# A change to a kernel

A Trainium2 kernel in raw Bass. Each change is traced through the code before it is run; then its result is given, and at the end why.

## The inputs

From the reference program:

~~~python
D_MODEL = 1024
BATCH = 1
SEQ = 256
DEPTH = 2
DEC_BATCH = 8
DEC_SEQ = 4
PAST_LEN = 256
PAGE_SIZE = 128
NSA_HEADS = 8
NSA_KV_HEADS = 2
NSA_GROUP = NSA_HEADS // NSA_KV_HEADS
HEAD_DIM = 64
NSA_WIDTH = NSA_HEADS * HEAD_DIM
KV_WIDTH = NSA_KV_HEADS * HEAD_DIM
CMP_BLOCK = 32
CMP_STRIDE = 16
CMP_HIDDEN = 128
SEL_BLOCK = 64
SEL_TOP_N = 16
SEL_FORCE = 1e4
WINDOW = 512
WIN_Q_BLOCK = 128
SEL_Q_BLOCK = 64
REL_BUCKETS = 32
REL_MAX_DIST = 128
M_HEADS = 4
M_HEAD_DIM = 128
M_WIDTH = M_HEADS * M_HEAD_DIM
CONV_W = 4
M_CHUNK = 64
D_FF = 2816
N_EXPERTS = 8
TOP_K = 2
MOE_BLOCK = 128
EPS = 1e-6
IN_WIDTHS = (NSA_WIDTH, KV_WIDTH, KV_WIDTH, KV_WIDTH, KV_WIDTH, KV_WIDTH, KV_WIDTH, 3 * NSA_HEADS, M_WIDTH, M_WIDTH, 2 * M_HEADS, D_MODEL, D_MODEL)
IN_COLS = NSA_WIDTH + 6 * KV_WIDTH + 3 * NSA_HEADS + 2 * M_WIDTH + 2 * M_HEADS + 2 * D_MODEL
kernel_name = 'nsa_mlstm_gated_hybrid_step'
~~~

The reference program's inputs, by name, type and shape:

~~~text
x_prompt: float32 [1, 256, 1024]
x_sample: float32 [8, 4, 1024]
cache_cmp_kv: float32 [2, 20, 128, 2, 2, 64]
cache_slc_kv: float32 [2, 20, 128, 2, 2, 64]
cache_win_kv: float32 [2, 8, 256, 2, 2, 64]
state_mlstm_C: float32 [2, 8, 4, 128, 128]
state_mlstm_n: float32 [2, 8, 4, 128]
state_mlstm_m: float32 [2, 8, 4]
state_mlstm_conv: float32 [2, 8, 3, 512]
page_table: int32 [8, 2]
rel_bias_table: float32 [32, 8]
norm_mix: float32 [2, 1024]
norm_ffn: float32 [2, 1024]
norm_final: float32 [1024]
w_in: float32 [2, 1024, 4384]
cmp_pe: float32 [2, 2, 32, 64]
cmp_w1: float32 [2, 2, 32, 64, 128]
cmp_w2: float32 [2, 2, 128, 64]
m_conv_w: float32 [2, 4, 512]
m_conv_b: float32 [2, 512]
m_qkv: float32 [2, 3, 4, 128, 128]
m_gate_bias: float32 [2, 2, 4]
m_norm: float32 [2, 512]
w_up_a: float32 [2, 512, 1024]
w_up_b: float32 [2, 512, 1024]
w_out: float32 [2, 1024, 1024]
ffn_w1: float32 [1, 1024, 2816]
ffn_w3: float32 [1, 1024, 2816]
ffn_w2: float32 [1, 2816, 1024]
moe_router: float32 [1, 1024, 8]
moe_w1: float32 [1, 8, 1024, 2816]
moe_w3: float32 [1, 8, 1024, 2816]
moe_w2: float32 [1, 8, 2816, 1024]
~~~

## The kernel

This version passes the check below. Parts that the changes do not touch are left out, as marked.

~~~python
from contextlib import ExitStack
import numpy as np
import concourse.bass as bass
from concourse import mybir
ALU = mybir.AluOpType
ACT = mybir.ActivationFunctionType
F32 = mybir.dt.float32
I32 = mybir.dt.int32
F32R = mybir.dt.float32r
AX = mybir.AxisListType
P = 128
D = 1024
KD = D // P
# ... lines 14 to 16 left out
N = T + NS
# ... lines 18 to 47 left out
def constants():
# ... lines 49 to 59 left out
    put("ones", np.ones((P, P)))
# ... lines 61 to 65 left out
    start = np.ones(N)
# ... lines 67 to 71 left out
    put("cvalid", np.stack([r >= 31, np.ones(P)], axis=1))
# ... lines 73 to 79 left out
    put("valid", np.stack([np.ones(P), np.ones(P), r < NS], axis=1))
# ... lines 81 to 121 left out
    def __init__(self, sem, per, first=0, n=None):
        self.sem, self.per, self.first, self.n = sem, per, first, per if n is None else n
    def at(self, l, k=None):
        return l * self.per + self.first + (self.n if k is None else k)
# ... lines 126 to 128 left out
def build(nc, a, outs):
    with ExitStack() as ctx:
# ... lines 131 to 140 left out
        def take(n, at=None):
# ... lines 142 to 153 left out
        hT = take(KD * N).rearrange("p (k n) -> p k n", k=KD)
# ... lines 155 to 182 left out
        xsq = take(KD * N, X_at + 2316).rearrange("p (k n) -> p k n", k=KD)
# ... lines 184 to 249 left out
        at = [RAW_AT]
# ... lines 251 to 264 left out
        at = [RAW_AT]
# ... lines 266 to 274 left out
        yg = [t.rearrange("p k n -> p (k n)")[:, 0:2 * D].rearrange("p (r c) -> p r c", r=2) for t in (hT, xT, hT)]
# ... lines 276 to 287 left out
        sq_out = [t.rearrange("p k n -> p (k n)")[:, 0:D] for t in (hT, xT)]
# ... lines 289 to 298 left out
        destf, gate2 = (rtake(6).rearrange("p (m r) -> p m r", m=3) for _ in range(2))
        nbB = rtake(P)
        gmx, gsum, fss, frs, rsd = (rtake(3) for _ in range(5))
        fsq = rtake(6).rearrange("p (m i) -> p m i", m=3)
        rel, gother = rtake(6), rtake(6)
        nbase, warm = rtake(1), rtake(1)
        Gl, Gr = (xin[:, i * 3 * P:(i + 1) * 3 * P].rearrange("p (m s) -> p m s", m=3) for i in range(2))
        GlT = rtake(N)
        cnt, nblk, estart, eend, nb2 = (rtake(1) for _ in range(5))
        ge1, ge2, Mw, off = (rtake(NITEM) for _ in range(4))
        desti = nc.alloc_sbuf_tensor_at("slots", [P, 6], I32, offset=BASE + 4 * TOT + 128)
        cvec = small[:, 0:2]
        nm = small[:, 2:6].rearrange("p (i r) -> p i r", i=2)
        sums = small[:, 6:10].rearrange("p (i r) -> p i r", i=2)
        gg = small[:, 10:14].rearrange("p (i r) -> p i r", i=2)
        cmx = small[:, 14:22]
        csm = small[:, 22:30]
        m0c = small[:, 30:38]
        snm = small[:, 38:41]
        ssm = small[:, 41:44]
        sgg = small[:, 44:47]
        dn = small[:, 48:51]
        dn2 = small[:, 52:55]
        dn3 = small[:, 56:59]
        mout = small[:, 60:69]
        warm_m = small[:, 69:70]
        gns = take(72).rearrange("p (m c) -> p m c", m=3)
        router = take(KD * NE).rearrange("p (k e) -> p k e", k=KD)
        ps = ctx.enter_context(nc.psum_tensor("ps", [P, 8, 512], F32))
        scr = nc.dram_tensor("bias_scratch", (H, WB), F32)
        gscr = nc.dram_tensor("gate_scratch", (2, NS, 24), F32)
        scr, gscr = scr.ap(), gscr.ap()
        xd = nc.dram_tensor("token_slots", (NITEM * P, D), F32).ap()
        def ev(name, per=1):
            return Event(ctx.enter_context(nc.semaphore(name)), per)
        wl = [ev(f"weights_in_{s}", 10) for s in range(3)]
        s_setup, w8_st, hank = ev("setup_in", 16 * 14).steps(80, 16, 128)
        s_xin = ev("x_in")
        y_st = ev("y_st", 16 * 3)
        pt_in, st_cmp = ev("pages_in"), ev("st_cmp", 16)
# ... lines 339 to 345 stand in the diff
        xg_ev, q_ev, kv_ev, u_ev, cst_ev, uc_d, if_ev, qz_ev = ev("mixer_vector", 26).steps(8, 4, 6, 4, 1, 1, 1, 1)
        cv_ev, gs_ev, o_ev, uc_a, ct_a, kt_ev, lf_a, lf_a2, row_a, hid_ev, kc_a = ev("mixer_scalar", 19).steps(
            1, 1, 4, 1, 5, 1, 1, 1, 1, 2, 1)
        lf_d, ct_d, lf_d2, row_d, c_ev, mqk_ev, hidr_ev, kc_d = ev("compress_vector", 19).steps(1, 4, 1, 1, 2, 8, 1, 1)
        cs_pe, cx_d, cx_a, cx_n, cx_t, pct_ev = (ev("cs_pe", 2), ev("cx_sub", 2), ev("cx_exp", 2), ev("cx_norm", 2),
                                                 ev("cx_tr", 2), ev("pct_ev", 2))
        s_pe, sa_ev, nm_ev, ex_ev, p_ev, t_pe, pt_ev, pv_pe, on_ev = (
            ev("scores_pe", 16), ev("scores_taken", 16), ev("rowmax", 16), ev("probs", 16), ev("probs_gated", 16),
            ev("probsT_pe", 16), ev("probsT_ev", 16), ev("pv_pe", 16), ev("on_ev", 2))
        sw_in = ev("past_in", 28 * 16)
        skt_pe, skt_a, skt_d = ev("skt_pe", 8), ev("skt_evA", 4), ev("skt_evD", 4)
        ss_pe, sadd, snm_ev, sex_ev, sps_ev, st_pe, spt_ev, spv_pe, son_ev = (
            ev("s_scores_pe", 2), ev("s_taken", 2), ev("s_max", 2), ev("s_probs", 2), ev("s_gated", 2),
            ev("s_probsT", 2), ev("s_probsT_ev", 2), ev("s_pv_pe", 2), ev("s_on_ev", 2))
        gsS_st, gsS_in = ev("sample_gates", 32).steps(16, 16)
        m0_in, c0_in, n0_in = ev("m0_in", 16), ev("c0_in", 16), ev("n0_in", 16)
        rt_pe, vt_pe = ev("mlstm_in_tensor", 7).steps(1, 6)
        rt_ev, wcb_ev, vt_ev = ev("mlstm_in_scalar", 5).steps(1, 1, 3)
        ktk_ev = ev("ktok_ev", 3)
        mz_ev = ev("mqz_ev")
        mb_pe, md_ev, me_ev, ma_ev, num_pe, mh_ev = (ev("mb_pe", 4), ev("md_ev", 4), ev("me_ev", 4), ev("ma_ev", 4),
                                                    ev("num_pe", 4), ev("mh_ev", 4))
        cp_pe, om_pe, no_pe = ev("mlstm_out_tensor", 6).steps(1, 4, 1)
        var2_ev, hn_ev, om_ev = ev("mlstm_out_vector", 9).steps(1, 4, 4)
        cp_ev, ms_ev, sd2_ev, no_ev = ev("mlstm_out_scalar", 4).steps(1, 1, 1, 1)
        cn_pe, cn_ev = ev("state_tensor", 4), ev("state_vector", 4)
        vz_ev, cs_ev = ev("vz_ev", 4), ev("c0_scaled", 4)
        gt_pe, gt_ev = ev("channel_gate_pe", 16), ev("channel_gate_ev", 16)
        fa_pe, f_pe, wo_pe = ev("merge_tensor", 24).steps(8, 8, 8)
        fa_ev, f_ev, wo_ev = ev("merge_vector", 24).steps(8, 8, 8)
        st_kv, st_state = ev("st_kv", 16 * 12), ev("st_state", 16 * 8)
        st_win = ev("st_win", 16)
        ff_pe, ff_a, ff_sil, ff_m, ff_h, ff_g = (ev("ff_pe", 22), ev("ff_scaled", 22), ev("ff_silu", 22), ev("ff_mult", 22), ev("ff_high", 22),
                                           ev("ff_low", 22))
        f_in = [ev(f"ffn_in_{i}") for i in range(NFRAW)]
        f_hi, f_lo, hh_ev, hl_ev = ev("ffn_unit_high", 34), ev("ffn_unit_low", 34), ev("rows_high_ev", KD), ev("rows_low_ev", KD)
        fy_pe, fy_ev = ev("fy_pe", 16), ev("fy_ev", 8)
        def fy_at(d):
            return fy_pe.at(0, 4 * (d // 2) + 3 + d % 2)
        def ffn_used(u):
            if u < 22:
                return ff_pe.sem, ff_pe.at(0, 2 * (u // 2) + 2)
            d, part = (u - 22) // 3, (u - 22) % 3
            return fy_pe.sem, fy_pe.at(0, 4 * d + (1, 2, 4)[part])
# ... lines 390 to 412 left out
        ident, ones, rev = c("ident"), c("ones"), c("rev")
# ... lines 414 to 441 left out
        def _(sp):
# ... lines 443 to 464 left out
            def mixer_chunk(l, j):
# ... lines 466 to 469 left out
                if j in cols:
# ... lines 471 to 475 left out
                    elif j == 4:
# ... lines 477 to 481 left out
                elif j == 5:
                    put(s, split(pslot(s, 32, P), a["cmp_w1"][l].rearrange("v (j p) e -> p (v j) e", p=P), (0, 11, 22, 32)))
                elif j == 6:
# ... lines 485 to 487 left out
            def half_chunk(l, name):
# ... lines 489 to 497 left out
                elif kind == "G":
# ... lines 499 to 511 left out
            for l in range(2):
# ... lines 513 to 528 left out
                if l == 0:
# ... lines 530 to 532 left out
                    for u in range(34):
# ... lines 534 to 536 left out
                        elif u == 3:
                            sp.wait_ge(wo_pe.sem, wo_pe.at(0, 4))
                        elif u >= NFRAW:
# ... lines 540 to 544 left out
                        else:
                            (d, part) = ((u - 22) // 3, (u - 22) % 3)
                            f0, f1 = FPART[part], FPART[part + 1]
# ... lines 548 to 575 left out
                    unit(0, "A", 0, 3, 3)
                    sp.wait_ge(st_kv.sem, st_kv.at(1))
                    sp.wait_ge(st_state.sem, st_state.at(1))
                    wf = a["vecs"][V_FFN + 8:V_FFN + 9, :]
                    sp.dma_start(wffn, bass.AP(wf.tensor, wf.offset, [[0, P], [1, D]])).then_inc(wf_in.sem, 16)
                    sp.wait_ge(wo_pe.sem, wo_pe.at(1, 4))
                    unit(0, "A", 0, 2, 2)
                    sp.wait_ge(wo_pe.sem, wo_pe.at(1, 6))
                    unit(0, "A", 1, 0, 4)
                    sp.wait_ge(wo_pe.sem, wo_pe.at(1, 8))
                    unit(0, "A", 1, 1, 5)
                    gf = a["vecs"][V_FIN:V_FIN + 1, :]
                    sp.dma_start(gfin, bass.AP(gf.tensor, gf.offset, [[0, P], [1, D]])).then_inc(gf_in.sem, 16)
                    sp.wait_ge(items.sem, items.at(0))
                    n1 = sp.value_load(itemi[0:1, NITEM + 1:NITEM + 2], min_val=1, max_val=NITEM - 1)
                    with sp.Fori(0, n1) as w:
                        e0 = sp.value_load(itemi[0:1, bass.ds(w, 1)], min_val=0, max_val=NE - 1)
                        e1 = sp.value_load(itemi[0:1, bass.ds(w + 1, 1)], min_val=0, max_val=NE - 1)
                        for i in range(NB_U):
                            u = i + AHEAD
                            kind, ch, j = BODY[u % NB_U]
                            sp.wait_ge(used.sem, NB_U * w + u + 7)
                            sp.sem_inc(asked.sem, 1)
                            unit(e1 if (kind, ch) == ("A", 0) or u >= NB_U else e0, kind, ch, j, (LEAD + u) % NRAW)
                    e0 = sp.value_load(itemi[0:1, bass.ds(n1, 1)], min_val=0, max_val=NE - 1)
                    for u in range(AHEAD, len(LAST)):
                        kind, ch, j = LAST[u]
                        sp.wait_ge(used.sem, NB_U * n1 + u + 7)
                        sp.sem_inc(asked.sem, 1)
                        unit(e0, kind, ch, j, (LEAD + u) % NRAW)
            for m in range(2):
                sp.wait_ge(fo_d.sem, fo_d.at(0, m + 1))
                sp.dma_start(outs["y_p"][0, m * P:m * P + P, :], xo[:, m, :]).then_inc(y_st.sem, 16)
            sp.wait_ge(fo_d.sem, fo_d.at(0, 3))
            sp.dma_start(outs["y_s"].rearrange("b t c -> (b t) c"), xo[0:NS, 2, :]).then_inc(y_st.sem, 16)
            sp.wait_ge(y_st.sem, y_st.at(0))
        @block.tensor
        def _(pe):
            def mm(out, lhsT, rhs, start=True, stop=True):
                return nc.tensor.matmul(out, lhsT, rhs, start=start, stop=stop)
# ... lines 616 to 628 stand in the diff
            m.then_inc(w8_pe.sem, 1)
            tr(ps[:, 2, 0:P], vrow[:, 0:P])
            tr(ps[:, 2, P:P + 24], vrow[0:24, P:2 * P]).then_inc(vt_pe0.sem, 1)
            pe.wait_ge(w8_ev.sem, w8_ev.at(0))
            rs = c("rowsel").rearrange("p (t r) -> p t r", t=TS)
            for t in range(TS):
                mm(ps[:, 3, 0:PAST], rs[0:H, t, :], w8[0:H, 3 - t:3 - t + PAST], t == 0, t == TS - 1)
            for t in range(TS):
                new = w8[0:H, DIM0 - t:DIM0 - t + TS]
                new = bass.AP(new.tensor, new.offset, [new.ap[0], [0, NB], [1, TS]])
                mm(ps[:, 3, PAST:N], rs[0:H, t, :], new, t == 0, t == TS - 1)
            for t in range(TS):
                m = mm(ps[:, 3, N:N + NC_BLK], rs[0:H, t, :], w8[0:H, 34 - t:34 - t + 16 * 14 + 1:16], t == 0, t == TS - 1)
            m.then_inc(bp1_pe.sem, 1)
            pe.wait_ge(s_xin.sem, s_xin.at(0, 80))
            for k in range(KD):
                if k >= 4:
                    pe.wait_ge(xt_ev.sem, xt_ev.at(0, k - 3))
                b = 4 + k % 4
                for m in range(3):
                    i = tr(ps[:, b, m * P:m * P + ROWS[m]], xtok[0:ROWS[m], m, k * P:k * P + P])
                i.then_inc(xt_pe.sem, 1)
            pe.wait_ge(hank.sem, hank.at(0))
            pe.wait_ge(xt_ev.sem, xt_ev.at(0, 8))
            for i in range(4):
                m = mm(ps[:, 4 + i, :], rev, Lh[:, 2 * i:2 * i + 2, 0:T])
            m.then_inc(bp1_pe.sem, 1)
            pe.wait_ge(bp_ev.sem, bp_ev.at(0, 1))
            for q in range(hq):
                m = mm(ps[:, 3, 256 * q:256 * q + 120], rev, Lh[:, :, 159 - P * q:159 - P * q + 225:16])
            m.then_inc(bp1_pe.sem, 1)
            for l in range(2):
                if l == 0:
                    pe.wait_ge(bp_ev.sem, bp_ev.at(0))
                    pe.wait_ge(vt_ev0.sem, vt_ev0.at(0))
                else:
                    pe.wait_ge(fy_ev.sem, fy_ev.at(0))
# ... lines 666 to 677 stand in the diff
                    m = tr(ps[:, 7, h * 24:h * 24 + 24], cvp[0:24, h * P:h * P + P])
                m.then_inc(cv_pe.sem, 1)
                for f in range(2):
                    pe.wait_ge(wl[(1 + f) % 3].sem, mixer_in(l, 1 + f))
                    w = pslot(1 + f, KD, KV_HALF)
                    for m in range(3):
                        b = (4 + 3 * f + m) % 8
                        if b < 2:
                            pe.wait_ge(q_ev.sem, q_ev.at(l, b + 1))
                        elif b == 7:
                            pe.wait_ge(cv_ev.sem, cv_ev.at(l))
                        for k in range(KD):
                            if f == 0 and m == 0:
                                pe.wait_ge(h_ev.sem, h_ev.at(2 * l, k + 1))
                            i = mm(ps[0:ROWS[m], b, 0:KV_HALF], hT[:, k, m * P:m * P + ROWS[m]], w[:, k, :], k == 0, k == KD - 1)
                        i.then_inc(kv_pe.sem, 1)
                pe.wait_ge(wl[0].sem, mixer_in(l, 3))
                w = pslot(0, KD, 512)
                for h in range(MH):
                    if h < 2:
                        pe.wait_ge(q_ev.sem, q_ev.at(l, 3 + h))
                    else:
                        pe.wait_ge(kv_ev.sem, kv_ev.at(l, h - 1))
                    for k in range(KD):
                        m = mm(ps[:, 2 + h, 0:N], w[:, k, h * P:h * P + P], hT[:, k, :], k == 0, k == KD - 1)
                    m.then_inc(u_pe.sem, 1)
                pe.wait_ge(wl[1].sem, mixer_in(l, 4))
                w = pslot(1, KD, 548)
                for h in range(MH):
                    pe.wait_ge(kv_ev.sem, kv_ev.at(l, 3 + h))
                    for k in range(KD):
                        m = mm(ps[:, (6 + h) % 8, 0:N], w[:, k, h * P:h * P + P], hT[:, k, :], k == 0, k == KD - 1)
                    m.then_inc(o_pe.sem, 1)
                pe.wait_ge(u_ev.sem, u_ev.at(l))
                for k in range(KD):
                    m = mm(ps[0:36, 2, 0:N], w[:, k, 512:548], hT[:, k, :], k == 0, k == KD - 1)
                m.then_inc(if_pe.sem, 1)
                pe.wait_ge(cmp_in.sem, cmp_in.at(l))
                for s in range(9):
                    if s >= 2:
# ... lines 718 to 763 left out
                def gate_tile(n, bank, part=None):
# ... lines 765 to 767 left out
                    if n >= 2 and part != 1:
                        pe.wait_ge(gt_ev.sem, gt_ev.at(l, n - 1))
                    for k in range(KD) if part is None else range(4 * part, 4 * part + 4):
                        m = mm(ps[:, bank, 0:N], w[:, k, (d % 2) * P:(d % 2) * P + P], hT[:, k, :], k == 0, k == KD - 1)
                    if part != 0:
# ... lines 773 to 854 left out
                def sample_values(t, bank, gate, gate_bank):
                    pe.wait_ge(spt_ev.sem, spt_ev.at(l, t + 1))
                    mm(ps[:, bank, 0:P], VcS[0:64, t, :], PTn[0:64, 2 * P:3 * P], True, False)
                    for b in range(4):
                        for r in range(2):
                            for g in range(2):
                                mm(ps[:, bank, 32 * b:32 * b + 32], swV[:, r, b, g, :], PTs[:, r, g, 32 * b:32 * b + 32],
                                   False, False)
                            gate_part(gate, gate_bank, 2 * b + r)
                    for r in range(2):
                        x = 384 + 256 * r
                        m = mm(ps[:, bank, 0:P], kv[0:NS, 2, x:x + P], PTn[0:NS, r * P:r * P + P], False, r == 1)
                    m.then_inc(spv_pe.sem, 1)
                def gate_part(n, bank, k):
# ... lines 869 to 873 left out
                    m = mm(ps[:, bank, 0:N], w[:, k, (d % 2) * P:(d % 2) * P + P], hT[:, k, :], k == 0, k == KD - 1)
# ... lines 875 to 931 left out
                def up_half(x, d, bank):
# ... lines 933 to 935 left out
                    for k in range(4):
                        m = mm(ps[:, bank, 0:N], w[:, 4 * x + k, (d % 2) * P:(d % 2) * P + P], src[:, k, :], k == 0, k == 3)
# ... lines 938 to 987 left out
                    if h == 3:
                        pe.wait_ge(fa_ev.sem, fa_ev.at(l, 7))
                    for m in range(3):
                        i = tr(ps[:, OM_BANK[h], m * P:m * P + ROWS[m]], hm[0:ROWS[m], m, h, :])
                    i.then_inc(om_pe.sem, 1)
                pe.wait_ge(fa_ev.sem, fa_ev.at(l))
                pe.wait_ge(om_ev.sem, om_ev.at(l))
                for d in range(8):
                    if d >= 2:
                        pe.wait_ge(f_ev.sem, f_ev.at(l, d - 1))
                    up_half(1, d, 5 - d % 2)
                    if d in (0, 2, 4):
                        state_update(1 + d // 2)
                    if d == 6:
                        pe.wait_ge(cn_ev.sem, cn_ev.at(l))
                        tr(ps[0:NS, 3, 0:P], C0[:, :, :, 128:129].rearrange("p b h e -> p (b h e)"))
                        tr(ps[0:MH, 3, P:2 * P], Cp[:, :, 128:129].rearrange("p h e -> p (h e)"))
                        for h in range(MH):
                            m = tr(ps[0:27, 6, h * P:h * P + P], cstage[:, h, :])
                        m.then_inc(no_pe.sem, 1)
                pe.wait_ge(f_ev.sem, f_ev.at(l))
                pe.wait_ge(no_ev.sem, no_ev.at(l))
                def by_tokens(k):
                    pe.wait_ge(wo_ev.sem, wo_ev.at(1, k + 1))
                    for m in range(3):
                        n = ROWS[m]
                        i = tr(ps[0:n, 2 + 2 * m + k // 4, (k % 4) * P:(k % 4) * P + P], xT[:, k, m * P:m * P + n])
                    if k % 4 == 3:
                        i.then_inc(xt2_pe.sem, 1)
                    i = mm(ps[64:72, 6, 0:N], router[:, k, :], xT[:, k, :], k == 0, k == KD - 1)
                    if k == KD - 1:
                        i.then_inc(lgt_pe.sem, 1)
                for d in range(8):
                    sem, at, w = in_of(f"W{d // 2}", l)
                    pe.wait_ge(sem, at)
                    if d >= 4 and l == 0:
                        pe.wait_ge(wo_ev.sem, wo_ev.at(l, d - 3))
                    if d >= 2 and l == 1:
                        pe.wait_ge(wo_ev.sem, wo_ev.at(l, d - 1))
                    b = d % 4 if l == 0 else d % 2
# ... lines 1028 to 1036 stand in the diff
                        mm(o, wh, xh, first, False)
                        mm(o, wh, xl, False, False)
                        return mm(o, wlo, xh, False, last)
                    for f in range(22):
                        b = 1 + 2 * (f % 3)
                        if f >= 3:
                            pe.wait_ge(ff_m.sem, ff_m.at(0, f - 2))
                        for x in range(2):
                            u = f - f % 2 + x
                            wh, wlo = (t.rearrange("p (k x) -> p k x", k=KD)[:, :, (f % 2) * P:(f % 2) * P + P]
                                       for t in (fhi[u % NFHI], flow[u % NFRAW]))
                            if f % 2 == 0:
                                pe.wait_ge(f_lo.sem, f_lo.at(0, u + 1))
                            if f < 2:
                                pe.wait_ge(wo_ev.sem, wo_ev.at(0, 6 + x if f == 0 else 8))
                            for k in range(KD):
                                if f == 0 and x == 0:
                                    pe.wait_ge(hl_ev.sem, hl_ev.at(0, k + 1))
# ... lines 1055 to 1061 stand in the diff
                            pe.wait_ge(fy_ev.sem, fy_ev.at(0, d - 2))
                        for part in range(3):
                            u = 22 + 3 * (d // 2) + part
                            f0, f1 = FPART[part], FPART[part + 1]
                            pe.wait_ge(f_lo.sem, f_lo.at(0, u + 1))
                            if d == 0:
                                pe.wait_ge(ff_g.sem, ff_g.at(0, f1))
                            for i in range(2):
                                wh, wlo = (t[:, 0:256 * (f1 - f0)].rearrange("p (f x) -> p f x", x=256)[:, :, i * P:i * P + P]
                                           for t in (fhi[u % NFHI], flow[u % NFRAW]))
                                for f in range(f0, f1):
                                    m = triple(ps[:, YBANK[(d + i) % 4], 0:N], wh[:, f - f0, :], wlo[:, f - f0, :],
# ... lines 1074 to 1081 stand in the diff
                    pe.sem_inc(used.sem, 8)
                    pe.wait_ge(lgt_d.sem, lgt_d.at(0))
                    for m in range(3):
                        i = nc.tensor.transpose(ps[0:ROWS[m], 0, 320 + 8 * m:328 + 8 * m], srow[64:72, m * P:m * P + ROWS[m]],
                                                ident[64:72, 64:72])
                    i.then_inc(lg_pe.sem, 1)
                    pe.wait_ge(xt2_ev.sem, xt2_ev.at(0))
                    pe.wait_ge(sel_d.sem, sel_d.at(0))
                    for m in range(3):
                        n = ROWS[m]
                        for j in range(m):
                            mm(ps[0:n, 6, 64 + 8 * m:72 + 8 * m], ones[:, 0:n], sel[:, j, :], j == 0, False)
                        mm(ps[0:n, 6, 64 + 8 * m:72 + 8 * m], c("tri")[0:n, 0:n], sel[0:n, m, :], m == 0, True)
                    for m in range(3):
                        i = mm(ps[0:NE, 6, 96:97], sel[0:ROWS[m], m, :], ones[0:ROWS[m], 0:1], m == 0, m == 2)
                    i.then_inc(pos_pe.sem, 1)
                    pe.wait_ge(x0_d.sem, x0_d.at(0))
                    for k in range(KD):
                        for m in range(3):
                            n = ROWS[m]
                            i = mm(ps[:, 4 + k // 4, (k % 4) * P:(k % 4) * P + P], h2[0:n, m, k * P:k * P + P], Sel0[0:n, m, :],
                                   m == 0, m == 2)
                    i.then_inc(x_pe.sem, 1)
                    pe.wait_ge(pos_d.sem, pos_d.at(0))
                    mm(ps[0:NE, 6, 100:101], c("etri")[0:NE, :], nblk[0:NE, :])
                    for m in range(3):
                        mm(ps[0:ROWS[m], 6, 104 + 8 * m:112 + 8 * m], nbB[0:NE, 0:ROWS[m]], c("etri")[0:NE, :])
                    mm(ps[:, 6, 148:149], nbB[0:NE, :], ones[0:NE, 0:1]).then_inc(nb_pe.sem, 1)
                    def turn_item():
                        for k in range(KD):
                            i = tr(ps[:, 4 + k // 4, (k % 4) * P:(k % 4) * P + P], xin[:, k * P:k * P + P])
                        i.then_inc(x_pe.sem, 1)
                    def product(o, xh, xl, wh, wlo, first, last):
                        mm(o, xh, wh, first, False)
                        mm(o, xh, wlo, False, False)
                        return mm(o, xl, wh, False, last)
                    def up(c, j, g):
                        n = 2 * CHW[c]
                        wh, wlo = (t[:, 0:2 * n].rearrange("p (k n) -> p k n", k=2) for t in (Wh[g % 3], Wl[g % NRAW]))
                        for i in range(2):
# ... lines 1122 to 1141 left out
                    def item(w, units):
                        turn_gated(w, 0)
                        for u, (kind, c, j) in enumerate(units):
# ... lines 1145 to 1148 left out
                            elif (kind, c, j) == ("C", 2, 0):
# ... lines 1150 to 1164 left out
                    for j in range(LEAD):
                        pe.wait_ge(lo.sem, j + 1)
                        up(0, j, j)
                        if j == 0:
                            pe.wait_ge(nb_d.sem, nb_d.at(0))
                            mm(ps[0:1, 6, 128:128 + NITEM], c("eidx")[0:NE, :], Mw[0:NE, :])
                            mm(ps[0:1, 6, 128 + NITEM:129 + NITEM], nblk[0:NE, :], ones[0:NE, 0:1]).then_inc(it_pe.sem, 1)
# ... lines 1172 to 1185 left out
        def _(act):
# ... lines 1187 to 1190 left out
            def norm(idx, done=None, k0=0):
                if done is None:
                    act.wait_ge(xt_ev.sem, xt_ev.at(0, 8))
                for k in range(k0, KD):
                    if done is not None:
                        act.wait_ge(done.sem, done.at(idx // 2 if idx % 2 else 0, k + 1))
                    fn(hT[:, k, :], xT[:, k, :], ACT.Square).then_inc(sq_ev.sem, 1)
                act.wait_ge(var_ev.sem, var_ev.at(idx))
                fn(srow, srow, ACT.Sqrt).then_inc(sd_ev.sem, 1)
                act.wait_ge(cv_pe.sem, cv_pe.at(idx // 2))
                copy(uext[:, :, T + 3:UE].rearrange("p h (b x) -> p h b x", b=NB)[:, :, :, 0:3],
                     ps[:, 7, 0:96].rearrange("p (h b x) -> p h b x", h=MH, b=NB)).then_inc(cv_ev.sem, 1)
# ... lines 1203 to 1207 left out
            for l in range(2):
                if l == 0:
                    fn(warm_m, c("eps"), ACT.Sqrt)
                norm(2 * l, fy_ev if l == 1 else None, 6 * l)
# ... lines 1212 to 1245 left out
                def gate_tanh(n, bank):
                    x, d = GATE_TILES[n]
                    act.wait_ge(gt_pe.sem, gt_pe.at(l, n + 1))
                    fn(gsig[d // 4][:, x, d % 4, :], ps[:, bank, 0:N], ACT.Tanh, scale=0.5).then_inc(gt_ev.sem, 1)
# ... lines 1250 to 1348 left out
                if l == 0:
# ... lines 1350 to 1358 left out
                    for k in range(KD):
                        act.wait_ge(h_ev.sem, h_ev.at(1, k + 1))
                        copy(hTh[k], hT[:, k, :]).then_inc(hh_ev.sem, 1)
                        act.wait_ge(wo_ev.sem, wo_ev.at(0, k + 1))
                        fn(xsq[:, k, :], xT[:, k, :], ACT.Square).then_inc(sq_ev.sem, 1)
# ... lines 1364 to 1367 left out
                    act.wait_ge(var_ev.sem, var_ev.at(1))
                    fn(srow, srow, ACT.Sqrt).then_inc(sd_ev.sem, 1)
# ... lines 1370 to 1381 left out
                    for u in range(26, 34):
# ... lines 1383 to 1385 left out
                        if u in (28, 31, 33):
                            for k in (2 * ((u - 26) // 3), 2 * ((u - 26) // 3) + 1):
                                act.wait_ge(fy_ev.sem, fy_ev.at(0, k + 1))
                                fn(hT[:, k, :], xT[:, k, :], ACT.Square).then_inc(sq_ev.sem, 1)
                else:
# ... lines 1391 to 1464 left out
                    def square_rows(i):
                        for m in range(3):
                            n = ROWS[m]
                            e = fn(hT.rearrange("p k n -> p (k n)")[0:n, 512 * m:512 * m + 512], ps[0:n, 2 + 2 * m + i, :],
# ... lines 1469 to 1485 left out
                    act.wait_ge(fsum_d.sem, fsum_d.at(0))
                    fn(rsd, rsd, ACT.Sqrt, scale=1.0 / D, bias=c("eps")).then_inc(rsd_a.sem, 1)
                    act.wait_ge(lgx_d.sem, lgx_d.at(0))
                    fn(gx[:, :, :], gx[:, :, :], ACT.Exp).then_inc(lgx_a.sem, 1)
                    item_high(0)
                    high_first(3)
                    act.wait_ge(items.sem, items.at(0))
                    n1 = act.value_load(itemi[0:1, NITEM + 1:NITEM + 2], min_val=1, max_val=NITEM - 1)
                    for u in range(2):
                        b = (LEAD + u) % NRAW
                        act.wait_ge(raw_in[b].sem, landed(BODY, u))
                        act.wait_ge(used.sem, u + 10)
                        copy(Wh[(LEAD + u) % 3], raw[b]).then_inc(hi.sem, 1)
                    act.wait_ge(used.sem, 12)
                    fn(sl[:, 0:CHW[0]], ab_ps[:, 0:CHW[0]], ACT.Silu).then_inc(m_sil.sem, 1)
                    act.wait_ge(raw_in[0].sem, landed(BODY, 2))
                    act.wait_ge(used.sem, 12)
                    copy(Wh[0], raw[0]).then_inc(hi.sem, 1)
                    with act.Fori(0, n1) as w:
                        item(w, BODY)
                    item(n1, LAST)
            def final_std(m):
                n = ROWS[m]
                act.wait_ge(fa_d.sem, fa_d.at(0, m + 1))
                fn(fss[0:n, m:m + 1], fss[0:n, m:m + 1], ACT.Sqrt, scale=1.0 / D, bias=c("eps")[0:n, :]).then_inc(fr_a.sem, 1)
            for m in range(3):
                n = ROWS[m]
                for i in range(2):
                    act.wait_ge(fx_d.sem, fx_d.at(0, 2 * m + i + 1))
                    fn(sq_out[m % 2][0:n, 512 * i:512 * i + 512], x2[0:n, m, 512 * i:512 * i + 512], ACT.Square,
                       accum_out=fsq[0:n, m, i:i + 1]).then_inc(fs_a.sem, 1)
                if m >= 1:
                    final_std(m - 1)
            final_std(2)
        @block.vector
        def _(dve):
            V = nc.vector
            def tt(out, x, y, op):
                return V.tensor_tensor(out, x, y, op)
            def bc(x, n):
# ... lines 1526 to 1532 stand in the diff
                V.reciprocal(srow, srow)
                dve.drain()
                for k in range(KD):
                    V.scalar_tensor_tensor(out=hT[:, k, :], in0=xT[:, k, :], scalar=vT[:, col + k:col + k + 1],
                                               in1=srow, op0=ALU.mult, op1=ALU.mult).then_inc(h_ev.sem, 1)
            dve.wait_ge(w8_pe.sem, w8_pe.at(0))
            for i in range(2):
                m = tt(w8[0:H, 272 * i:272 * i + 272], ps[0:H, i, 0:272], c("future")[0:H, 272 * i:272 * i + 272], ALU.add)
            m.then_inc(w8_ev.sem, 1)
            V.memset(ssum[:, :, :], 1.0)
            V.memset(R, 0.0)
            V.memset(Qz[:, :, :], 0.0)
            dve.wait_ge(bp1_pe.sem, bp1_pe.at(0))
            own = c("own").rearrange("p (m x) -> p m x", m=2)
            for t in range(2):
                V.tensor_copy(biasS[:, t, 0:PAST], ps[:, 3, 0:PAST])
                tt(biasS[:, t, PAST:N], ps[:, 3, PAST:N], own[:, t, :], ALU.add)
            V.tensor_copy(biasSc, ps[:, 3, N:N + NC_BLK]).then_inc(bp_ev.sem, 1)
            dve.wait_ge(bp2_pe.sem, bp2_pe.at(0))
            V.tensor_copy(biasP[:, :, :].rearrange("p (i h) x -> p i (h x)", i=4), ps[:, 4:8, :]).then_inc(bp_ev.sem, 1)
            dve.wait_ge(bp3_pe.sem, bp3_pe.at(0))
            for q in range(2):
                m = V.tensor_copy(biasC[:, q, :, :], ps[:, 3, 256 * q:256 * q + 120].rearrange("p (h n) -> p h n", h=H))
            m.then_inc(bp_ev.sem, 1)
            dve.wait_ge(s_xin.sem, s_xin.at(0, 80))
            dve.wait_ge(vt_ev0.sem, vt_ev0.at(0))
            tt(router[:, :, :], router[:, :, :], rep(vT[:, V_FFN + 8:V_FFN + 16], NE), ALU.mult)
            def rows_weighted(l, k):
                V.tensor_scalar(xg[:, k, :], xT[:, k, :], vT[:, V_MIX + 8 * l + k:V_MIX + 8 * l + k + 1], None, ALU.mult
                                ).then_inc(xg_ev.sem, 1)
            for l in range(2):
                dve.wait_ge(vt_ev0.sem, vt_ev0.at(0))
                if l == 0:
                    for k in range(KD):
                        dve.wait_ge(xt_ev.sem, xt_ev.at(0, k + 1))
                        rows_weighted(0, k)
                norm(2 * l, V_MIX + 8 * l)
                for g in range(G):
                    dve.wait_ge(q_pe.sem, q_pe.at(l, g + 1))
                    V.scalar_tensor_tensor(out=qT[:, g, :], in0=ps[:, g, 0:N], scalar=HD ** -0.5, in1=srow,
# ... lines 1573 to 1837 left out
                    tt(hm[0:NS, 2, h, :], hm[0:NS, 2, h, :], bc(ssi[0:NS, 2, h:h + 1], MD), ALU.mult).then_inc(hn_ev.sem, 1)
                gate_a(6)
                gate_a(7)
                dve.wait_ge(o_ev.sem, o_ev.at(l))
                for h in range(MH):
                    dve.wait_ge(om_pe.sem, om_pe.at(l, h + 1))
                    V.scalar_tensor_tensor(out=omT[:, h, :], in0=ps[:, OM_BANK[h], 0:N],
                                           scalar=vT[:, V_MN + 4 * l + h:V_MN + 4 * l + h + 1],
                                           in1=oT[:, h, :], op0=ALU.mult, op1=ALU.mult).then_inc(om_ev.sem, 1)
                state_added(0)
                for d in range(8):
                    dve.wait_ge(f_pe.sem, f_pe.at(l, d + 1))
                    x = gsig[d // 4][:, :, d % 4, :]
                    V.scalar_tensor_tensor(out=x[:, 1, :], in0=x[:, 1, :], scalar=1.0, in1=ps[:, 5 - d % 2, 0:N],
                                           op0=ALU.add, op1=ALU.mult)
                    dve.drain()
                    tt(merged[:, d, :], x[:, 0, :], x[:, 1, :], ALU.add).then_inc(f_ev.sem, 1)
                    if d in (0, 2, 4):
                        state_added(1 + d // 2)
                def lowest(g, n):
                    tt(Wl[g % NRAW][:, 0:n], raw[g % NRAW][:, 0:n], Wh[g % 3][:, 0:n].bitcast(F32), ALU.subtract
                       ).then_inc(lo.sem, 1)
                def unit_low(u):
                    dve.wait_ge(f_hi.sem, f_hi.at(0, u + 1))
                    n = FU if u < 22 else 256 * (FPART[(u - 22) % 3 + 1] - FPART[(u - 22) % 3])
                    tt(flow[u % NFRAW][:, 0:n], fraw[u % NFRAW][:, 0:n], fhi[u % NFHI][:, 0:n].bitcast(F32), ALU.subtract
                       ).then_inc(f_lo.sem, 1)
                def rows_low(k):
                    dve.wait_ge(hh_ev.sem, hh_ev.at(0, k + 1))
                    tt(hTl[k], hT[:, k, :], hTh[k].bitcast(F32), ALU.subtract).then_inc(hl_ev.sem, 1)
                if l == 0:
                    dve.wait_ge(st_kv.sem, st_kv.at(0))
                for d in range(8):
                    dve.wait_ge(wo_pe.sem, wo_pe.at(l, d + 1))
                    b = d % 4 if l == 0 else d % 2
                    V.scalar_tensor_tensor(out=xT[:, d, :], in0=ps[:, b, 0:N], scalar=0.5, in1=xT[:, d, :],
                                           op0=ALU.mult, op1=ALU.add).then_inc(wo_ev.sem, 1)
                    if l == 0:
                        dve.drain()
                        V.tensor_scalar(hT[:, d, :], xT[:, d, :], vT[:, V_FFN + d:V_FFN + d + 1], None, ALU.mult
# ... lines 1878 to 1883 stand in the diff
                        dve.wait_ge(hi.sem, d // 2 - 1)
                        lowest(d // 2 - 2, UW)
# ... lines 1886 to 1891 stand in the diff
                    V.reciprocal(srow, srow)
                    dve.wait_ge(st_state.sem, st_state.at(0))
                    dve.drain()
                    unit_low(2)
                    unit_low(3)
                    for f in range(24):
                        if 1 <= f < 23:
                            t = f - 1
                            b = 1 + 2 * (t % 3)
                            dve.wait_ge(ff_pe.sem, ff_pe.at(0, f))
                            if t >= 2:
                                dve.wait_ge(ff_m.sem, ff_m.at(0, t - 1))
                                dve.wait_ge(ff_g.sem, ff_g.at(0, t - 1))
                            tt(sil[:, t % 2, :], ps[:, b, 0:N], srow, ALU.mult).then_inc(ff_a.sem, 1)
                            tt(gf[:, t % 2, :], ps[:, b + 1, 0:N], srow, ALU.mult)
                            dve.wait_ge(ff_sil.sem, ff_sil.at(0, f))
                            dve.drain()
                            tt(gf[:, t % 2, :], gf[:, t % 2, :], sil[:, t % 2, :], ALU.mult).then_inc(ff_m.sem, 1)
                        if f >= 2:
                            dve.wait_ge(ff_h.sem, ff_h.at(0, f - 1))
                            tt(fgl[:, f - 2, :], gf[:, f % 2, :], fgh[:, f - 2, :].bitcast(F32), ALU.subtract).then_inc(ff_g.sem, 1)
                        if f % 2 == 0 and 2 <= f:
                            unit_low(f + 2)
                            unit_low(f + 3)
                    for u in range(26, 34):
                        unit_low(u)
                        if u in (27, 30, 33):
                            for d in (2 * ((u - 27) // 3), 2 * ((u - 27) // 3) + 1):
                                dve.wait_ge(fy_pe.sem, fy_at(d))
                                tt(xT[:, d, :], xT[:, d, :], ps[:, YBANK[d % 4], 0:N], ALU.add).then_inc(fy_ev.sem, 1)
                                dve.drain()
                                rows_weighted(1, d)
                    for d in (6, 7):
                        dve.wait_ge(fy_pe.sem, fy_at(d))
                        tt(xT[:, d, :], xT[:, d, :], ps[:, YBANK[d % 4], 0:N], ALU.add).then_inc(fy_ev.sem, 1)
                        dve.drain()
                        rows_weighted(1, d)
                else:
                    dve.wait_ge(st_state.sem, st_state.at(1))
                    dve.wait_ge(st_kv.sem, st_kv.at(1))
# ... lines 1932 to 1997 left out
                    V.tensor_scalar(nbB[0:NE, :], ones[0:NE, :], nblk[0:NE, :], None, ALU.mult).then_inc(pos_d.sem, 1)
# ... lines 1999 to 2341 left out
~~~

## The check

Each version is built for the chip and then run in the instruction-level simulator with its race detector on. The run must end, and the outputs must be finite and agree with the reference within bounds. A version can fail by a data race, a semaphore race, a deadlock, NaN or inf, wrong values, a read of memory that it has not written, or a refusal by the build. The simulator fills memory that was never written with NaN and refuses most reads of bytes that still belong to an earlier tile.

## Change 1, to the kernel above

~~~diff
--- before.py
+++ after.py
@@ -339,7 +339,7 @@
         w8_pe, vt_pe0, bp1_pe, xt_pe, bp2_pe, bp3_pe = ev("setup_tensor", 13).steps(1, 1, 1, 8, 1, 1)
         w8_ev, bp_ev = ev("setup_vector", 4).steps(1, 3)
         vt_ev0, xt_ev = ev("setup_scalar", 9).steps(1, 8)
-        sq_ev, ss_pe0, var_ev, sd_ev, h_ev = ev("sq_done", KD), ev("sumsq_pe"), ev("var_done"), ev("std_done"), ev("h_done", KD)
+        sq_ev, sqsum_ev, ss_pe0, var_ev, sd_ev, h_ev = ev("sq_done", KD), ev("sq_summed"), ev("sumsq_pe"), ev("var_done"), ev("std_done"), ev("h_done", KD)
         cvp_in, cmp_in = ev("conv_in", 16), ev("cmp_in", 16 * 34)
         q_pe, cv_pe, kv_pe, u_pe, o_pe, if_pe, ct_pe, kt_pe, hid_pe, mqk_pe, kc_pe = ev("mixer_tensor", 41).steps(
             4, 1, 6, 4, 4, 1, 9, 1, 2, 8, 1)
@@ -616,13 +616,10 @@
             def tr(out, x):
                 k = x.shape[0]
                 return nc.tensor.transpose(out, x, ident[0:k, 0:k])
-            def norm(idx, k0, k1):
+            def norm(idx):
                 bank, squares = (7, xsq) if idx == 1 else (4, hT)
-                for k in range(k0, k1):
-                    pe.wait_ge(sq_ev.sem, sq_ev.at(idx, k + 1))
-                    i = mm(ps[:, bank, 0:N], ones, squares[:, k, :], k == 0, k == KD - 1)
-                if k1 == KD:
-                    i.then_inc(ss_pe0.sem, 1)
+                pe.wait_ge(sqsum_ev.sem, sqsum_ev.at(idx))
+                mm(ps[:, bank, 0:N], ones, squares[:, 0, :]).then_inc(ss_pe0.sem, 1)
             pe.wait_ge(s_setup.sem, s_setup.at(0))
             for i in range(2):
                 m = mm(ps[0:H, i, 0:272], tab[0:NBUCKET, :], c("bucket")[0:NBUCKET, 272 * i:272 * i + 272])
@@ -666,12 +663,12 @@
                 pe.wait_ge(wl[0].sem, mixer_in(l, 0))
                 w = pslot(0, KD, 512)
                 for g in range(G):
-                    if g == 1:
-                        norm(2 * l, 0 if l == 0 else KD - 2, KD)
                     for k in range(KD):
                         if g == 0:
                             pe.wait_ge(xg_ev.sem, xg_ev.at(l, k + 1))
                         m = mm(ps[:, g, 0:N], w[:, k, g * P:g * P + P], xg[:, k, :], k == 0, k == KD - 1)
+                        if g == 1 and k == 3:
+                            norm(2 * l)
                     m.then_inc(q_pe.sem, 1)
                 pe.wait_ge(cvp_in.sem, cvp_in.at(l))
                 for h in range(MH):
@@ -1028,9 +1025,7 @@
                     for k in range(KD):
                         m = mm(ps[:, b, 0:N], w[:, k, (d % 2) * P:(d % 2) * P + P], merged[:, k, :], k == 0, k == KD - 1)
                     m.then_inc(wo_pe.sem, 1)
-                    if d >= 2 and l == 0:
-                        norm(1, d - 2, d - 1)
-                    elif d >= 2:
+                    if d >= 2:
                         by_tokens(d - 2)
                 if l == 0:
                     def triple(o, wh, wlo, xh, xl, first, last):
@@ -1055,7 +1050,7 @@
                                 m = triple(ps[:, b + x, 0:N], wh[:, k, :], wlo[:, k, :], hTh[k], hTl[k],
                                            k == 0, k == KD - 1)
                             if f == 0 and x == 0:
-                                norm(1, KD - 2, KD)
+                                norm(1)
                         m.then_inc(ff_pe.sem, 1)
                     for d in range(0, 8, 2):
                         if d >= 4:
@@ -1074,8 +1069,6 @@
                                                fgh[:, f, :], fgl[:, f, :], f == 0, f == 21)
                                 if i == 1 or part == 2:
                                     m.then_inc(fy_pe.sem, 1)
-                            if d >= 2 and part < 2:
-                                norm(2, d - 2 + part, d - 1 + part)
                 else:
                     by_tokens(KD - 2)
                     by_tokens(KD - 1)
@@ -1526,7 +1519,19 @@
                 return bass.AP(x.tensor, x.offset, list(x.ap[:-1]) + [[0, n]]) if x.ap[-1][1] == 1 else x
             def rep(x, n):
                 return bass.AP(x.tensor, x.offset, list(x.ap) + [[0, n]])
+            def squares_paired(idx, sq, k):
+                dve.wait_ge(sq_ev.sem, sq_ev.at(idx, k + 2))
+                tt(sq[:, k, :], sq[:, k, :], sq[:, k + 1, :], ALU.add)
+            def squares_summed(idx, sq):
+                dve.drain()
+                tt(sq[:, 0, :], sq[:, 0, :], sq[:, 2, :], ALU.add)
+                tt(sq[:, 4, :], sq[:, 4, :], sq[:, 6, :], ALU.add)
+                dve.drain()
+                tt(sq[:, 0, :], sq[:, 0, :], sq[:, 4, :], ALU.add).then_inc(sqsum_ev.sem, 1)
             def norm(idx, col):
+                for k in range(0 if idx == 0 else 6, KD, 2):
+                    squares_paired(idx, hT, k)
+                squares_summed(idx, hT)
                 dve.wait_ge(ss_pe0.sem, ss_pe0.at(idx))
                 V.tensor_scalar(srow, ps[:, 4, 0:N], 1.0 / D, EPS, ALU.mult, ALU.add).then_inc(var_ev.sem, 1)
                 dve.wait_ge(sd_ev.sem, sd_ev.at(idx))
@@ -1878,6 +1883,8 @@
                                         ).then_inc(h_ev.sem, 1)
                         if d >= 1:
                             rows_low(d - 1)
+                        if d in (2, 4, 6):
+                            squares_paired(1, xsq, d - 2)
                         if d in (5, 6):
                             unit_low(d - 5)
                     if l == 1 and d in (4, 6):
@@ -1886,6 +1893,8 @@
                 dve.drain()
                 if l == 0:
                     rows_low(KD - 1)
+                    squares_paired(1, xsq, 6)
+                    squares_summed(1, xsq)
                     dve.wait_ge(ss_pe0.sem, ss_pe0.at(1))
                     V.tensor_scalar(srow, ps[:, 7, 0:N], 1.0 / D, EPS, ALU.mult, ALU.add).then_inc(var_ev.sem, 1)
                     dve.wait_ge(sd_ev.sem, sd_ev.at(1))
~~~

### Trace

1. The diff in its order:
 - A new event `sqsum_ev` ("sq_summed", per 1).
 - PE `norm(idx)` loses its k loop. It waits on `sqsum_ev` and issues one matmul of `squares[:, 0, :]` into bank 7 (idx 1) or bank 4.
 - In the q projection, `norm(2 * l)` moves inside group g=1, after k=3.
 - In the output projection, the l=0 partial `norm(1, d - 2, d - 1)` is gone.
 - In the FFN, `norm(1)` stays at f=0, x=0.
 - In the down projection, `norm(2, d - 2 + part, ...)` is gone.
 - DVE gains `squares_paired` and `squares_summed`, and its `norm` calls them on hT.
 - In the DVE l=0 loop, `squares_paired(1, xsq, d - 2)` comes at d = 2, 4, 6.
 - After that loop come the pair for 6 and `squares_summed(1, xsq)`.

2. Semaphore values. `at(l)` is l*per + n, so `sqsum_ev.at(0)`, `at(1)`, `at(2)` are 1, 2, 3. Only `squares_summed` increments it, from DVE, once per norm: idx 0, 1, 2. PE waits in the same order. `ss_pe0` also gets one increment per norm, as `ss_pe0.at(idx)` expects. The counts agree.

3. idx 0 by hand. ACT squares k = 0..7 into hT, reaching sq_ev 8. DVE runs k = 0, 2, 4, 6, waiting for 2, 4, 6, 8. The sums land in slots 0, 2, 4, 6. Then comes a drain, 0+=2 and 4+=6, a drain, 0+=4. Slot 0 holds all eight squares, and the ones matmul sums over partitions. The value is right for idx 0.

4. Do the same-engine reads get stale data? The Trainium skill's VectorE page says the implicit pipeline flush does not make a same-engine read-after-write safe. Here the explicit `dve.drain()` stands between the pairs and level two, and again before the last add. The two level-two adds touch disjoint slots 0/2 and 4/6. The pair adds are mutually disjoint too. No hazard remains.

5. Could idx 0 deadlock? PE at g=1, k=3 waits for DVE's sum. DVE needs only ACT's squares, which need `xt_ev` 8 and so the earlier transposes. DVE issued all eight `rows_weighted(0, k)` before `norm`, so PE passes g=0. DVE then waits `ss_pe0`, which PE gives before `q_pe` of g=1. There is no cycle.

6. Does the matmul nested in an open group harm it? The group for g=1 lives in bank 1, the norm in bank 4. Per the Trainium skill's PSUM page a start matmul clears bits in its own bank only, so bank 1 keeps its partial sum. Bank 4 was read by DVE under `bp2_pe`, and PE waits `bp_ev.at(0)` for l=0; for l=1 it waits `fy_ev.at(0)`. Bank 4 is next written by the kv product at f=0, m=0, behind `h_ev.at(2 * l, k + 1)`, which follows DVE's read of `ps[:, 4, 0:N]`. Closed.

7. hT overwrite in `norm`: DVE writes hT as normalised rows after `sd_ev`, which follows `var_ev`, which follows `ss_pe0`, the completion of the matmul that reads slot 0. For idx 0, slots 1 to 7 are read by DVE itself before that. Ordered.

8. idx 1 by hand. At d=2, `squares_paired(1, xsq, 0)` waits for sq_ev 8+2 = 10. ACT makes squares 0 and 1 after `h_ev.at(1, 2)`, `wo_ev.at(0, 2)` and its own copy. DVE has issued those increments by d=1, and `rows_low(1)` before it already waits for the copy of k=1. At d=4 the target is 12, at d=6 it is 14, and after the loop k=6 needs 16. ACT can always advance. All four pairs are covered, so slot 0 is the full sum.

9. Can PE and DVE block at idx 1? PE at f=0, x=0 needs `f_lo` 1 (`unit_low(0)` at d=5) and `hl_ev` up to 8, where `rows_low(7)` is issued before the last pair. It then waits `sqsum_ev` 2, issued by DVE before DVE's wait on `ss_pe0`. No cycle. Bank 7 is not among banks 1 to 6 of the FFN's `f` loop, so a single write there meets none of that loop's.

10. idx 2 by hand. Squares come from ACT: the printed loop at u = 28, 31, 33 writes hT slots 0..5, and `norm(2 * l, fy_ev, 6 * l)` adds 6 and 7, so sq_ev ends at 24. DVE's `range(0 if idx == 0 else 6, KD, 2)` gives only k = 6 for idx 2. That makes slot 6 = s6+s7. Does something else pair (0,1), (2,3), (4,5) for idx 2?

11. The helper is new, so any call must be in an added line. The added calls are those with idx 1 on xsq, and the one inside `norm`. The DVE down-projection loop `for u in range(26, 34)` does `tt(xT...)`, drain, `rows_weighted(1, d)` and no pairing. It is untouched by the diff. Slots 0, 2 and 4 therefore still hold s0, s2, s4 alone.

12. `squares_summed(2, hT)` then gives s0+s2+s4+s6+s7. Slots 1, 3 and 5 are never added, and PE reads only slot 0. The variance misses 3 of 8 feature blocks, 384 of 1024 features. For comparable blocks it is about 5/8 of the true value, and srow after the reciprocal of the root is about 1.26 times too large.

13. Is it masked? Layer 1's hT and qT are scaled by srow, so q, k, v, gates and the mLSTM inputs are all off by about a quarter, and layer 1's cache and state outputs with them. The values stay finite and positive under the root, so no NaN arises.

14. Is the read at idx 2 ordered? The wait for k=6 is sq_ev 24, which covers all ACT squares, so slots 0, 2, 4 are read after being written. The removed PE waits on sq_ev guarded only the removed matmuls.

15. The operands of the new adds are SBUF tiles on VectorE with equal shapes and the same start partition. The layout of xsq's neighbours is in left-out lines, but the writes stay within xsq.

16. Weighing: ordering, banks and counts close at every new place. One fault is certain on every schedule, the missing pairs for the second layer's first norm. The forecast is a completed run whose outputs are finite and differ well beyond rounding.

Verdict before the run: it gives wrong values (chance of passing: 3 in 100).

### Result

The version deadlocked.

~~~text
DeadlockException: Deadlock detected!
simulate(): machine quiescent with 55 timeline(s) still parked — deadlock:
  core 0 I-10193: parked on SemWait { wait: SyncWait { sync_type: semaphore, id: 195, ant_name: Some("fy_pe"), wait_mode: sem_ge_imm, wait_value: Some(16), wait_reg: None }, receive_overhead_ns: 8 }
  core 0 I-2061: parked on SemWait { wait: SyncWait { sync_type: semaphore, id: 175, ant_name: Some("merge_vector"), wait_mode: sem_ge_imm, wait_value: Some(41), wait_reg: None }, receive_overhead_ns: 29 }
  core 0 I-220: parked on SemWait { wait: SyncWait { sync_type: semaphore, id: 174, ant_name: Some("merge_tensor"), wait_mode: sem_ge_imm, wait_value: Some(20), wait_reg: None }, receive_overhead_ns: 0 }
[cut]
~~~

## Trying a fix

The message, cut after three of 55 timelines, shows `fy_pe` at 16, which is `fy_pe.at(0)`; `merge_vector` at 41, which is `wo_ev.at(1, 1)`; and `merge_tensor` at 20, which is `wo_pe.at(0, 4)`. No printed cycle explains them: each pair's `sq_ev` count comes from squares that need nothing later, and each `sqsum_ev` precedes its `ss_pe0` wait. What remains is the added semaphore. `merge_tensor` is the 75th allocated through `ev` and has a number near 174, so the numbers begin near 100, and the left-out events likely fill the rest up to 256. The line that adds "sq_summed" is therefore the likely trigger. A repair has to carry that count without another semaphore; "var_done" suits, since VectorE increments both, in order. Step 11's missing pairs of the third norm need mending too.

~~~diff
--- before.py
+++ after.py
@@ -340,5 +340,6 @@
         w8_ev, bp_ev = ev("setup_vector", 4).steps(1, 3)
         vt_ev0, xt_ev = ev("setup_scalar", 9).steps(1, 8)
-        sq_ev, sqsum_ev, ss_pe0, var_ev, sd_ev, h_ev = ev("sq_done", KD), ev("sq_summed"), ev("sumsq_pe"), ev("var_done"), ev("std_done"), ev("h_done", KD)
+        sq_ev, ss_pe0, sd_ev, h_ev = ev("sq_done", KD), ev("sumsq_pe"), ev("std_done"), ev("h_done", KD)
+        sqsum_ev, var_ev = ev("var_done", 2).steps(1, 1)
         cvp_in, cmp_in = ev("conv_in", 16), ev("cmp_in", 16 * 34)
         q_pe, cv_pe, kv_pe, u_pe, o_pe, if_pe, ct_pe, kt_pe, hid_pe, mqk_pe, kc_pe = ev("mixer_tensor", 41).steps(
@@ -1530,5 +1531,5 @@
                 tt(sq[:, 0, :], sq[:, 0, :], sq[:, 4, :], ALU.add).then_inc(sqsum_ev.sem, 1)
             def norm(idx, col):
-                for k in range(0 if idx == 0 else 6, KD, 2):
+                for k in range(0, KD, 2):
                     squares_paired(idx, hT, k)
                 squares_summed(idx, hT)
~~~

The sum and the variance now share "var_done": 1 and 2 for the first norm, 3 and 4, then 5 and 6, all from VectorE in program order, so the semaphore total returns to that of the passing kernel. The third norm adds all eight squares behind `sq_ev` 24. The new waits form no cycle. The main risk is that the deadlock rests on a left-out line rather than on the semaphore total, which the cut message cannot settle. Chance of passing: 46 in 100.

The patched version deadlocked.

~~~text
DeadlockException: Deadlock detected!
simulate(): machine quiescent with 55 timeline(s) still parked — deadlock:
  core 0 I-10199: parked on SemWait { wait: SyncWait { sync_type: semaphore, id: 194, ant_name: Some("fy_pe"), wait_mode: sem_ge_imm, wait_value: Some(16), wait_reg: None }, receive_overhead_ns: 8 }
  core 0 I-2061: parked on DeviceAcquire { device: Engine { engine: PE, component: WAIT_STAGE }, role: OTHER, parts: DeviceParts { mask: 65535, mode: 0 } }
  core 0 I-2061: parked on SemWait { wait: SyncWait { sync_type: semaphore, id: 174, ant_name: Some("merge_vector"), wait_mode: sem_ge_imm, wait_value: Some(41), wait_reg: None }, receive_overhead_ns: 29 }
  core 0 I-2062: parked on DeviceAcquire { device: Engine { engine: PE, component: WAIT_STAGE }, role: OTHER, parts: DeviceParts { mask: 65535, mode: 0 } }
[cut]
~~~

### A second try, on top of the first

The first try's cause was wrong: returning the semaphore changed nothing, and the cut message still ends in deadlock. Now it shows I-2061 at TensorE's wait stage, so TensorE itself waits for `merge_vector` at 41, `wo_ev.at(1, 1)`. That is the first line of `by_tokens(0)`. The change replaced `if d >= 2 and l == 0` with its `elif d >= 2` by a bare `if d >= 2:`, so layer 0 calls `by_tokens(0)` too, at d = 2. By then `wo_pe` stands at 16 + 3 = 19. VectorE can bring `merge_vector` only to 19, and SyncE's wait for `wo_pe.at(0, 4)`, 20, in the first message, stays short for good. `fy_pe` at 16 is merely later work of layer 0. The repair has to supply the lost layer condition at that line; `by_tokens` belongs to layer 1 alone.

~~~diff
--- before.py
+++ after.py
@@ -1027,5 +1027,5 @@
                         m = mm(ps[:, b, 0:N], w[:, k, (d % 2) * P:(d % 2) * P + P], merged[:, k, :], k == 0, k == KD - 1)
                     m.then_inc(wo_pe.sem, 1)
-                    if d >= 2:
+                    if d >= 2 and l == 1:
                         by_tokens(d - 2)
                 if l == 0:
~~~

Layer 0 then issues only its projections with the waits `wo_ev.at(0, d - 3)`, and layer 1 keeps its calls as before. No count or space changes. The pairs for the third norm, added in the first try, cover the wrong values that this deadlock hid, and the shared "var_done" keeps both counts in VectorE's order. What is left is a race or aliasing in left-out lines around the squares in `xsq` and `hT`, which seems unlikely. Chance of passing: 88 in 100.

The patched version passed the check.

The run confirms that the layer condition cures the deadlock; the patched version was not run on a chip. It keeps the change's single matmul per norm over squares that VectorE has summed. The first try guessed at left-out events. Its "No printed cycle explains them" is false: `if d >= 2:` and `by_tokens` are printed. Sharing "var_done" did not cure the deadlock, and by the printed code the cure does not need it; no run shown has the layer condition without it. `range(0, KD, 2)` was tested only together with the rest.

## Why change 1 failed

An in-order engine must not wait for a count whose increments depend on its own later work. Before the change, the `elif` protected layer 0, because the first branch took every d from 2 up. By the code's own wait values a chip would hang too (not run); the Trainium skill's page on debugging hangs lists an unsatisfiable set of semaphore waits as a cause. For the third norm, the rule is that all eight slots must be folded before slot 0 is read.

The trace in hindsight. Step 1 recorded for the output projection only that the partial norm was gone, and no later step visited `if d >= 2:` or ran `by_tokens`. It was assumed that deleting the first branch left the second unchanged.

Step 8's "ACT can always advance" is false: after d=2, DVE gets no further `wo_pe`, so the pairs at d = 4 and 6 are never reached. Step 9's "No cycle" took PE's arrival at f=0 for granted. Step 16's claim that ordering closes everywhere and its forecast of a completed run fall with them.

Steps 10 to 12 found a second fault that stands in the code: idx 2 pairs only k=6. The failing run stops before it, so its wrong values were not seen. The patched version removes it with `range(0, KD, 2)`. The wrong values that the verdict named would need a run that gets past layer 0.

To carry over. When a change deletes the first branch of an if/elif, evaluate the surviving condition for every case that the deleted branch took, here layer 0, and work out the semaphore target of any wait it newly reaches.
